# A change to a kernel

A Trainium2 kernel in raw Bass. Each change is traced through the code before it is run; then its result is given, and at the end why.

## The inputs

From the reference program:

~~~python
D_MODEL = 1024
BATCH = 1
SEQ = 512
DEPTH = 1
HEAD_DIM = 64
A_Q_HEADS = 8
A_KV_HEADS = 2
A_GROUP = A_Q_HEADS // A_KV_HEADS
B_GROUPS = ((128, 1), (512, 4), (2048, 16))
B_HEADS_PER_GROUP = 4
B_HEADS = B_HEADS_PER_GROUP * len(B_GROUPS)
GRID_W = 64
ROPE_THETA = 10000.0
Q_BLOCK = 128
N_EXPERTS = 16
EXPERT_FF = 1024
EC_CAPACITY_FACTOR = 2
NORM_EPS = 1e-6
NEG_INF = -1e30
A_Q_W = A_Q_HEADS * HEAD_DIM
A_KV_W = A_KV_HEADS * HEAD_DIM
B_W = B_HEADS * HEAD_DIM
B_OUT_W = B_HEADS_PER_GROUP * HEAD_DIM
N_IN = A_Q_W + 2 * A_KV_W + 3 * B_W + 2 * D_MODEL
kernel_name = "hybrid_gqa2drope_dilated_alibi_ecmoe"
_drawn_inputs = setup_inputs
def setup_inputs(seed: int = 0) -> dict:
    key = jax.random.key(seed)
    ks = jax.random.split(key, 16)
    f32 = jnp.float32
    nrm = lambda k, shape, fan_in: jax.random.normal(k, shape, f32) * (fan_in ** -0.5)
    gain = lambda k, shape: 1.0 + 0.02 * jax.random.normal(k, shape, f32)
    return {
        "x": jax.random.normal(ks[0], (BATCH, SEQ, D_MODEL), f32),
        "norm1_g": gain(ks[1], (DEPTH, D_MODEL)),
        "w_in": nrm(ks[2], (DEPTH, D_MODEL, N_IN), D_MODEL),
        "b_gates": 0.1 * jax.random.normal(ks[3], (DEPTH, 2 * D_MODEL), f32),
        "q_norm_g": gain(ks[4], (DEPTH, HEAD_DIM)),
        "k_norm_g": gain(ks[5], (DEPTH, HEAD_DIM)),
        "w_o_a": nrm(ks[6], (DEPTH, A_Q_W, D_MODEL), A_Q_W),
        "w_o_b": nrm(ks[7], (DEPTH, B_OUT_W, D_MODEL), B_OUT_W),
        "w_out": nrm(ks[8], (DEPTH, D_MODEL, D_MODEL), D_MODEL),
        "norm2_g": gain(ks[9], (DEPTH, D_MODEL)),
        "w_router": nrm(ks[10], (DEPTH, D_MODEL, N_EXPERTS), D_MODEL),
        "w_gate": nrm(ks[11], (DEPTH, N_EXPERTS, D_MODEL, EXPERT_FF), D_MODEL),
        "w_up": nrm(ks[12], (DEPTH, N_EXPERTS, D_MODEL, EXPERT_FF), D_MODEL),
        "w_down": nrm(ks[13], (DEPTH, N_EXPERTS, EXPERT_FF, D_MODEL), EXPERT_FF),
        "normf_g": gain(ks[14], (D_MODEL,)),
    }
def setup_inputs(seed=0):
    import zlib
    import numpy as np
    out = dict(_drawn_inputs(seed))
    spreads = {}
    factors = {'norm1_g': 7.175,
     'b_gates': 7.675,
     'q_norm_g': 8.0,
     'k_norm_g': 8.0,
     'norm2_g': 3.278,
     'normf_g': 2.876}
    for name, (base, spread) in spreads.items():
        noise = np.random.default_rng([zlib.crc32(name.encode()), seed]).standard_normal(out[name].shape)
        drawn = base * np.exp(spread * noise) if base else spread * noise
        out[name] = __import__('jax').numpy.asarray(drawn.astype(out[name].dtype))
    for name, factor in factors.items():
        out[name] = (out[name] * factor).astype(out[name].dtype)
    return out
~~~

## The kernel

This version passes the check below. Parts that the changes do not touch are left out, as marked.

~~~python
import math
from contextlib import ExitStack
import numpy as np
import concourse.bass as bass
from concourse import mybir
ALU = mybir.AluOpType
ACT = mybir.ActivationFunctionType
F32 = mybir.dt.float32
F32R = mybir.dt.float32r
AX = mybir.AxisListType.X
P = 128
SEQ = 512
D = 1024
NT = SEQ // P
KC = D // P
HD = 64
A_HEADS, A_KV = 8, 2
B_GROUPS = ((128, 1), (512, 4), (2048, 16))
NG = len(B_GROUPS)
# ... lines 20 to 22 left out
NE = 16
FF = 1024
CAP = 2 * SEQ // NE
# ... lines 26 to 34 left out
COL_BV = COL_BK + B_W
COL_GA = COL_BV + B_W
COL_GB = COL_GA + D
# ... lines 38 to 43 stand in the diff
    out = [("a", i) for i in range((A_Q_W + 2 * A_KV_W) // P)]
    out += [("v", i) for i in range(B_W // P)]
    for hp in range(B_HPG // 2):
        out += [(kind, g, hp) for kind in "qk" for g in range(NG)]
    for j in range(KC):
        out += [("ga", j), ("gb", j), ("wo", j)]
    return out + [("out", i) for i in range(D // P)]
def encoder_block(nc, x, norm1_g, w_in, b_gates, q_norm_g, k_norm_g, w_o_a, w_o_b, w_out, norm2_g,
# ... lines 52 to 71 left out
    ident = sb("ident", [P], 104)
# ... lines 73 to 101 left out
    x2 = sb("x2", [NT, D], 80)
    squares2 = sb("squares2", [D], 105.5)
    h2T = sb("h2T", [2, KC, P], 96)
    aff = sb("aff", [NT, NE], 109.5)
    pos = sb("pos", [NT, NE], 109.75)
    slot_id = sb("slot_id", [CAP], 110)
    logit = sb("logit", [NT, NE], 110.25)
    w_rt = sb("w_rt", [KC, NE], 110.5)
    affT = sb("affT", [SEQ], 96)
    left = sb("left", [2, SEQ], 98)
    taken = sb("taken", [SEQ], 102)
    count = sb("count", [SEQ], 105.5)
    best = sb("best", [CAP], 111)
    HALF = KC // 2
    wslot = [sb(f"wslot{i}", [HALF, D], kib) for i, kib in
# ... lines 117 to 124 left out
    pick = sb("pick", [NT, 2, CAP], 100, F32R)
# ... lines 126 to 129 left out
    slot_rstd = sb("slot_rstd", [1], 111.25 + 1 / 32)
# ... lines 131 to 135 left out
    ssq, rstd = small[:, 32:36], small[:, 36:40]
# ... lines 137 to 139 left out
    smax, ssum, sinv = small[:, 172:176], small[:, 176:180], small[:, 180:184]
    ssq_half = small[:, 184:192]
    gq, gk = sb("gq", [HD], W0 + 70), sb("gk", [HD], W0 + 70.25)
    with ExitStack() as ctx:
        def sem(name):
            return ctx.enter_context(nc.semaphore(name))
        psum = ctx.enter_context(nc.psum_tensor("psum", [P, 8, 512], F32))
        bank = [psum[:, i, :] for i in range(8)]
# ... lines 148 to 152 left out
        tp = bank[4:8]
# ... lines 154 to 173 left out
        proj_read_dve = sem("proj_read_dve")
# ... lines 175 to 194 left out
        merged = sem("merged")
        silu_half = sem("silu_half")
        m_hi_done = sem("m_hi_done")
# ... lines 198 to 206 stand in the diff
        x2_turned = sem("x2_turned")
        h2T_act_done = sem("h2T_act_done")
        h2T_dve_done = sem("h2T_dve_done")
        w_rt_scaled = sem("w_rt_scaled")
        logits_done = sem("logits_done")
        route_turned = sem("route_turned")
        smax_done = sem("smax_done")
# ... lines 214 to 221 stand in the diff
        xin_turned = sem("xin_turned")
        xin_done = sem("xin_done")
        give_turned = sem("give_turned")
        give_done = sem("give_done")
        sig_done = sem("sig_done")
# ... lines 227 to 232 stand in the diff
        y_hi_done = sem("y_hi_done")
        y_lo_done = sem("y_lo_done")
        scattered = sem("scattered")
# ... lines 236 to 243 left out
        groups += [("gate", j, b) for j in range(KC) for b in range(2)]
        groups += [("res", p, c) for p in (0, 1) for c in range(NT)]
        groups += [("res", p, c) for p, c in ((2, 0), (2, 1), (3, 0), (3, 1), (2, 2), (3, 2), (2, 3), (3, 3))]
        g_at = {g: n for n, g in enumerate(groups)}
# ... lines 248 to 253 stand in the diff
        RES0 = g_at[("res", 0, 0)]
        N_COL = 2 * NG * 2
        N_TOK = 6 * NT
        def probs_of(u):
            return (probs_a if u < NA else probs_b)[u % 3]
        def wait_probs_free(eng, u):
            before = u - 3 if u < NA else max(u - 3, NA - 1)
            if before >= 0:
# ... lines 262 to 269 stand in the diff
        def half_at(p, matrix, h, e):
            return len(HALVES) * p + HALVES.index((matrix, h, e))
        ONCE = {3: SLOTS, 4: SLOTS + 1, 7: SLOTS + 2}
        recurring = [m for m in range(len(HALVES) * PAIRS) if m not in ONCE]
        def slot_of(m):
            return (ONCE[m], 0) if m in ONCE else divmod(recurring.index(m), SLOTS)[::-1]
        def wait_half_used(eng, m):
            slot, turn = slot_of(m)
# ... lines 278 to 284 stand in the diff
        def filled_at(plan, g):
            return next(i for i, steps in enumerate(plan) if steps >= KC * (g + 1))
        def q_of(hp, hh, g):
# ... lines 288 to 294 left out
        def wait_split(eng, n):
            eng.wait_ge(w_split, n + 1)
# ... lines 297 to 299 left out
        def wait_used(eng, n):
            kind, i = strips[n][0:2]
            if kind in "av":
                eng.wait_ge(proj_done, g_at[("tok", kind, i // 2, NT - 1)] + 1)
            elif kind in "qk":
                eng.wait_ge(proj_done, g_at[("col",) + strips[n]] + 1)
            elif kind == "wo":
                eng.wait_ge(branch_done, 2 * (i + 1))
            elif kind == "out":
                eng.wait_ge(proj_done, g_at[("res", i // 2, NT - 1)] + 1)
            else:
                eng.wait_ge(proj_done, g_at[("gate", i, int(kind == "gb"))] + 1)
        block = ctx.enter_context(nc.Block())
        @block.sync
        def _(sp):
            def load_x(c):
                sp.dma_start(x_in[:, c, :], x_t[:, c, :]).then_inc(x_tile_in[c], 16)
            def load_strip(n):
                s = strips[n]
                if n >= RING:
                    wait_split(sp, n - RING)
                raw = w_raw[:, n % RING]
                done = w_raw_in[n % RING]
                if s[0] == "wo":
                    cols = slice(P * s[1], P * (s[1] + 1))
                    sp.dma_start(raw[:, 0:OA, :], w_oa_k[:, :, cols]).then_inc(done, 16)
                    sp.dma_start(raw[:, OA:OA + OB, :], w_ob_k[:, :, cols]).then_inc(done, 16)
                    return
                if s[0] == "out":
                    sp.dma_start(raw, w_out_k[:, :, P * s[1]:P * (s[1] + 1)]).then_inc(done, 16)
# ... lines 330 to 332 left out
                elif s[0] == "k":
# ... lines 334 to 336 left out
                sp.dma_start(raw, w_in_k[:, :, col:col + P]).then_inc(done, 16)
            def load_half(m):
                p, entry = divmod(m, len(HALVES))
# ... lines 340 to 347 stand in the diff
                if n == 0:
                    load_x(1)
                if n == 1:
                    for c in range(2, NT):
                        load_x(c)
                if strips[n] in (("wo", 2), ("wo", 3), ("wo", 4)):
                    sp.wait_ge(pv_done, OA + OB)
                    load_half(strips[n][1] - 2)
                if strips[n] == ("out", 3):
                    sp.wait_ge(branch_done, 2 * KC)
                    sp.dma_start(x2[:, :, :], x_t).then_inc(x_again_in, 16)
                    sp.wait_ge(proj_done, g_at[("gate", KC - 1, 1)] + 1)
# ... lines 360 to 362 left out
            sp.wait_ge(m_lo_done, KC)
            load_half(8)
            wait_split(sp, len(strips) - 1)
            load_half(9)
            sp.wait_ge(proj_done, len(groups))
# ... lines 368 to 374 stand in the diff
                cols = slice(SEQ * f, SEQ * f + SEQ)
                sp.wait_ge(fin_done, n + 1)
                sp.dma_start(out_t[:, c, cols], fin[:, c, cols]).then_inc(out_written, 16)
            sp.wait_ge(out_written, 16 * 2 * NT)
        @block.gpsimd
        def _(pool):
            pool.memset(neg_half, -0.5).then_inc(neg_half_set, 1)
            pool.wait_ge(neg_half_set, 1)
            def power(sums, into, n, width, counted, done, first):
                pool.tensor_scalar(into, sums, 1.0 / width, EPS, ALU.mult, ALU.add).then_inc(counted, 1)
                pool.wait_ge(counted, first + 1)
                pool.tensor_tensor(into, into, neg_half[:, 0:n], ALU.pow).then_inc(done, 1)
            def rstd_of_x(c):
                pool.wait_ge(sumsq_done, c + 1)
                power(ssq[:, c:c + 1], rstd[:, c:c + 1], 1, D, ms_done, rstd_done, c)
            for c in range(NT):
                rstd_of_x(c)
            w = A_HEADS + A_KV
            for c in range(NT):
                pool.wait_ge(a_sumsq, c + 1)
# ... lines 395 to 400 stand in the diff
                pool.tensor_tensor(ssq[:, c:c + 1], ssq_half[:, 2 * c:2 * c + 1], ssq_half[:, 2 * c + 1:2 * c + 2],
                                   ALU.add).then_inc(ssq3_summed, 1)
                pool.wait_ge(ssq3_summed, c + 1)
                power(ssq[:, c:c + 1], rstd[:, c:c + 1], 1, D, ms_done, rstd3, 2 * NT + c)
        @block.scalar
        def _(act_):
            act_.dma_start(ident[:, :], identity).then_inc(ident_in, 16)
            act_.dma_start(g1_row[:, :], norm1_g[0].partition_broadcast(P)).then_inc(g1_in, 16)
            def square_x(c):
# ... lines 410 to 412 left out
                act_.activation(squares[:, :], x_in[:, c, :], ACT.Square,
                                accum_out=ssq[:, c:c + 1]).then_inc(sumsq_done, 1)
            def high_hT(c):
                act_.wait_ge(x_turned, c + 1)
                act_.activation(hT_hi[:, :, P * c:P * c + P], turned_two[c % 2], ACT.Copy).then_inc(hT_hi_done, 1)
            def split_hi(n):
# ... lines 419 to 423 left out
                act_.activation(hi, raw, ACT.Copy).then_inc(w_hi_done, 1)
            square_x(0)
            act_.dma_start(rope_in[:, :, :, :], rope).then_inc(rope_parts_in, 16)
            for dst, src in ((gq, q_norm_g), (gk, k_norm_g)):
                act_.dma_start(dst[:, :], src[0].partition_broadcast(P)).then_inc(rope_parts_in, 16)
# ... lines 429 to 444 left out
            act_.dma_start(w_rt[:, :, :], w_router[0].rearrange("(k p) e -> p k e", p=P)).then_inc(router_in, 16)
            act_.dma_start(slot_id[:, :], slots).then_inc(router_in, 16)
            def read_tok(kind, p, c):
                n = g_at[("tok", kind, p, c)]
                src = bank[bank_of[n]][:, 0:2 * P]
# ... lines 450 to 453 left out
                elif p < 2:
                    act_.activation(zA[:, c, 4 * p:4 * p + 4, :], src.rearrange("p (h d) -> p h d", d=HD),
                                    ACT.Copy).then_inc(proj_read_act, 1)
# ... lines 457 to 459 left out
            def read_turned(c):
                for b in range(3):
                    n = 3 * c + b
                    act_.wait_ge(a_turned, n + 1)
                    src = tp[n % 4][:, :].rearrange("p (h i) -> p h i", i=P)
                    cols = slice(P * c, P * c + P)
# ... lines 466 to 507 left out
            def high_col(g, hh):
                _, kind, grp, hp = col_groups[g]
                act_.wait_ge(proj_done, N_TOK + g + 1)
                src = bank[bank_of[N_TOK + g]]
# ... lines 512 to 562 left out
            for b in range(2):
                act_.wait_ge(proj_read_act, N_TOK + b + 1)
                act_.activation(stage_e[:, b, :], stage_e[:, b, :], ACT.Sigmoid,
                                bias=bg[:, KC * b:KC * b + 1]).then_inc(first_gates_open, 1)
            read_o(OA + 1)
            for j in range(KC):
                for b in range(2) if j else ():
                    n = g_at[("gate", j, b)]
                    act_.wait_ge(proj_done, n + 1)
                    act_.wait_ge(gates_used, 2 * j)
                    act_.activation(stage_e[:, b, :], bank[bank_of[n]], ACT.Sigmoid,
                                    bias=bg[:, KC * b + j:KC * b + j + 1]).then_inc(proj_read_act, 1)
                if j:
                    split_hi(at[("ga", j)] + RING)
                    split_hi(at[("gb", j)] + RING)
                act_.wait_ge(merged, j + 1)
                act_.activation(mT_hi[:, j, :], m_a[:, :], ACT.Copy).then_inc(m_hi_done, 1)
# ... lines 580 to 591 stand in the diff
                    act_.wait_ge(logits_done, c - 1)
                act_.activation(h2T[:, c % 2, 0:HALF, :],
                                tp[2 * (c % 2)][:, :].rearrange("p (k i) -> p k i", i=P), ACT.Copy)\
                    .then_inc(h2T_act_done, 1)
            def route_exp(c):
# ... lines 597 to 606 stand in the diff
                if p == 0:
                    act_.wait_ge(slot_rstd_done, 1)
                act_.activation(xin_of(p)[:, cols], bank[6 + f][:, :], ACT.Copy,
                                scale=1.0 if p else slot_rstd[:, 0:1]).then_inc(xin_read, 1)
            def high_xn(c):
                act_.activation(xn_hi[:, c, :], x2[:, c, :], ACT.Copy, scale=rstd[:, c:c + 1])\
# ... lines 613 to 618 left out
            def read_act(i):
                act_.wait_ge(act_turned, i + 1)
                act_.activation(actT[:, i % 2, :, :],
                                bank[2 * (i % 2)][:, :].rearrange("p (k i) -> p k i", i=P),
                                ACT.Copy).then_inc(actT_done, 1)
# ... lines 624 to 650 left out
            for n in range(8):
                c, f = divmod(n, 2)
                cols = slice(SEQ * f, SEQ * f + SEQ)
                act_.wait_ge(added, 8 * (PAIRS - 1) + n + 1)
                act_.activation(fin[:, c, cols], x2[:, c, cols], ACT.Square,
                                accum_out=ssq_half[:, n:n + 1]).then_inc(ssq3, 1)
        @block.tensor
        def _(pe):
# ... lines 659 to 663 left out
            def keep_clock(n, into=tp[1]):
                for _ in range(n):
                    pe.transpose(into[:, 0:P], ident[:, :], ident[:, :])
# ... lines 667 to 774 left out
            def values_a(i):
# ... lines 776 to 779 left out
                for k in range(NT):
                    for hh in range(2):
                        mm = pe.matmul(tp[2][HD * hh:HD * hh + HD, :], vA[:, k, HD * kv:HD * kv + HD],
                                       pT[:, hh, k, :], start=(k == 0), stop=(k == NT - 1))
                mm.then_inc(pv_done, 1)
            def values_b(hp):
# ... lines 786 to 792 left out
                for g in range(1, NG):
                    for c in range(NT):
                        for hh in range(2):
                            v0 = HD * (g * B_HPG + 2 * hp + hh)
                            cols = slice(P * c, P * c + P)
                            mm = pe.matmul(tp[2][HD * hh:HD * hh + HD, cols], vB[:, c, v0:v0 + HD],
# ... lines 799 to 814 left out
            pe.wait_ge(proj_read_dve, 2 * NG)
            pe.wait_ge(o_lo_done, OA)
            for hp in range(2):
# ... lines 818 to 834 left out
                if hp == 0:
                    for g in col_groups[3 * NG:]:
                        col_group(g, at[g[1:]])
                    pe.wait_ge(proj_read_dve, 2 * NG + 2)
                    values_b(0)
                    pe.wait_ge(proj_read_dve, 4 * NG)
# ... lines 841 to 843 left out
            for j in range(KC):
# ... lines 845 to 854 left out
                for b, (k0, k1) in enumerate(((0, OA), (OA, OA + OB))):
                    for k in range(k0, k1):
                        mm = split_product(tp[2 * (j % 2) + b][:, :], k - k0, k1 - k0,
# ... lines 858 to 880 stand in the diff
            for group in groups[RES0 + 1:RES0 + 13]:
                project(*group[1:])
            pe.wait_ge(w_rt_scaled, 1)
            turn_x2(0)
# ... lines 885 to 921 stand in the diff
                if p >= 2:
                    pe.wait_ge(added, 8 * (p - 1))
                cols = slice(SEQ * f, SEQ * f + SEQ)
                for c in range(NT):
                    if p == 0:
                        mm = pe.matmul(bank[6 + f][:, :], pick[:, c, :, :].bitcast(F32), x2[:, c, cols],
# ... lines 928 to 931 left out
                    for part in (xn_hi, xn_lo):
                        mm = pe.matmul(bank[6 + f][:, :], pick[:, c, :, :], part[:, c, cols],
                                       start=(c == 0 and part is xn_hi), stop=(c == NT - 1 and part is xn_lo))
                mm.then_inc(gathered, 1)
            def turn_xin(p, f):
                pe.wait_ge(xin_read, 2 * p + f + 1)
                rows = xin_of(p)[:, SEQ * f:SEQ * f + SEQ].rearrange("p (i k) -> p k i", k=HALF)
# ... lines 939 to 947 left out
            def gate_up(p, e, between=None):
                for h in range(2):
# ... lines 950 to 956 left out
                    for n, w in enumerate((w_gate, w_up)):
                        m = half_at(p, w, h, e)
                        slot = slot_of(m)[0]
                        wait_half_in(pe, m)
                        for k in range(HALF):
                            for f in range(2):
                                mm = pe.matmul(bank[2 * e + n][CAP * f:CAP * f + CAP, :],
                                               xinT[:, HALF * h + k, CAP * e:CAP * e + CAP],
                                               wslot[slot][:, k, SEQ * f:SEQ * f + SEQ],
# ... lines 966 to 971 stand in the diff
                pe.wait_ge(act_done, i + 1)
                for k in range(NT):
                    part = act[:, i % 2, :].rearrange("p (i k) -> p k i", k=NT)[:, k, :]
                    t = pe.transpose(bank[2 * (i % 2)][:, P * k:P * k + P], part, ident[:, :])
                t.then_inc(act_turned, 1)
            def down(p):
# ... lines 978 to 983 left out
                for h in range(2):
# ... lines 985 to 987 left out
                    for k in range(HALF):
                        for f in range(2):
                            for e in range(2):
                                slot = slot_of(halves[e])[0]
                                mm = pe.matmul(bank[4 + f][CAP * e:CAP * e + CAP, :],
# ... lines 993 to 995 left out
                                if k == HALF - 1 and f == 1:
                                    mm.then_inc(w_slot_used[slot], 1)
            def scatter(p, c):
                if c == 0:
                    pe.wait_ge(give_done, p + 1)
                for f in range(2):
# ... lines 1002 to 1006 left out
                    elif c or p:
                        pe.wait_ge(added, 8 * p + n - 1)
                    for part in (y_hi, y_lo):
# ... lines 1010 to 1017 stand in the diff
            keep_clock(6)
            for p in range(PAIRS):
                def scatter_before(step):
# ... lines 1021 to 1032 stand in the diff
                    gather_slots(p + 1, bank[1])
                    gather(p + 1, 0)
                turn_act(2 * p)
# ... lines 1036 to 1046 left out
        def _(dve):
            steps = [0]
            def settle(ins):
                ins.then_inc(dve_step, 1)
                steps[0] += 1
                dve.wait_ge(dve_step, steps[0])
            dve.wait_ge(g1_in, 16)
            def norm_x(c):
                dve.wait_ge(rstd_done, c + 1)
                dve.scalar_tensor_tensor(x_in[:, c, :], x_in[:, c, :], rstd[:, c:c + 1], g1_row[:, :],
                                         ALU.mult, ALU.mult).then_inc(x_normed, 1)
            def low_hT(c):
                dve.wait_ge(hT_hi_done, c + 1)
                cols = slice(P * c, P * c + P)
# ... lines 1061 to 1079 left out
            for n, g in enumerate((gq, gk)):
# ... lines 1081 to 1083 left out
                for b in range(2):
                    dst = rope_t[:, n, 1, :, :].rearrange("p c (a b i) -> p c a b i", a=2, b=2)[:, :, :, b, :]
                    src = rope_in[:, 1, :, :].rearrange("p c (a b i) -> p c a b i", a=2, b=2)[:, :, :, b, :]
# ... lines 1087 to 1204 left out
            for j in range(KC):
# ... lines 1206 to 1215 left out
                for b, m in enumerate((m_a, m_b)):
                    dve.tensor_tensor(m[:, :], stage_e[:, b, :], tp[2 * (j % 2) + b][:, :], ALU.mult)\
                        .then_inc(gates_used, 1)
                dve.wait_ge(gates_used, 2 * (j + 1))
                dve.tensor_tensor(m_a[:, :], m_a[:, :], m_b[:, :], ALU.add).then_inc(merged, 1)
# ... lines 1221 to 1223 left out
                split_lo(at[("wo", j)] + RING)
            def add_residual(p, c):
                n = g_at[("res", p, c)]
# ... lines 1227 to 1244 stand in the diff
                settle(dve.reciprocal(sinv[:, c:c + 1], ssum[:, c:c + 1]))
                dve.tensor_scalar(aff[:, c, :], logit[:, c, :], sinv[:, c:c + 1], None, ALU.mult)\
                    .then_inc(aff_done, 1)
            dve.wait_ge(router_in, 16 * 2)
            dve.wait_ge(gains_in, 16 * 3)
            dve.tensor_tensor(w_rt[:, :, :], w_rt[:, :, :], g2.unsqueeze(2).to_broadcast([P, KC, NE]),
                              ALU.mult).then_inc(w_rt_scaled, 1)
            dve.wait_ge(x_again_in, 16)
            for p in range(2):
                for group in groups[RES0 + NT * p:RES0 + NT * p + NT]:
# ... lines 1255 to 1257 left out
            for group in groups[RES0 + 8:RES0 + 13]:
                add_residual(*group[1:])
            read_h2(0)
# ... lines 1261 to 1302 stand in the diff
                dve.tensor_tensor(xinT[:, HALF * f:HALF * f + HALF, :],
                                  bank[6 + f][:, :].rearrange("p (k i) -> p k i", i=P), gain, ALU.mult)\
# ... lines 1305 to 1312 stand in the diff
            def read_give(p, src):
                dve.wait_ge(give_turned, p + 1)
                dve.tensor_copy(give[:, p % 2, :], src[:, :]).then_inc(give_done, 1)
            def activate(i):
                a = act[:, i % 2, :]
                dve.wait_ge(sig_done, i + 1)
                dve.tensor_tensor(a, a, bank[2 * (i % 2)][:, :], ALU.mult).then_inc(silu_half, 1)
                dve.wait_ge(silu_half, i + 1)
                wait_half_used(dve, half_at(i // 2, w_up, 1, i % 2))
                dve.tensor_tensor(a, a, bank[2 * (i % 2) + 1][:, :], ALU.mult).then_inc(act_done, 1)
            def low_y(p):
                for f in range(2):
                    dve.wait_ge(y_hi_done, 2 * p + f + 1)
                    cols = slice(SEQ * f, SEQ * f + SEQ)
                    dve.scalar_tensor_tensor(y_lo[:, cols], bank[4 + f][:, :], slot_aff[:, p % 2:p % 2 + 1],
                                             y_hi[:, cols].bitcast(F32), ALU.mult, ALU.subtract)\
                        .then_inc(y_lo_done, 1)
            def low_xn(c):
                dve.wait_ge(xn_hi_done, c + 1)
                dve.scalar_tensor_tensor(xn_lo[:, c, :], x2[:, c, :], rstd[:, c:c + 1],
                                         xn_hi[:, c, :].bitcast(F32), ALU.mult, ALU.subtract)\
                    .then_inc(xn_lo_done, 1)
            def add(p, tiles=range(NT)):
                for n in range(2 * tiles[0], 2 * tiles[-1] + 2):
                    c, f = divmod(n, 2)
# ... lines 1338 to 1352 stand in the diff
                    for c in range(NT):
                        low_xn(c)
# ... lines 1355 to 1360 stand in the diff
                        read_turned_xin(p + 1, f)
                    read_give(p + 1, bank[3])
                low_y(p)
            def finish(c):
                dve.wait_ge(rstd3, c + 1)
                for f in range(2):
                    cols = slice(SEQ * f, SEQ * f + SEQ)
                    dve.scalar_tensor_tensor(fin[:, c, cols], x2[:, c, cols], rstd[:, c:c + 1], gf[:, cols],
                                             ALU.mult, ALU.mult).then_inc(fin_done, 1)
            add(PAIRS - 1, range(NT - 1))
# ... lines 1371 to 1416 left out
~~~

## The check

Each version is built for the chip and then run in the instruction-level simulator with its race detector on. The run must end, and the outputs must be finite and agree with the reference within bounds. A version can fail by a data race, a semaphore race, a deadlock, NaN or inf, wrong values, a read of memory that it has not written, or a refusal by the build. The simulator fills memory that was never written with NaN and refuses most reads of bytes that still belong to an earlier tile. The race detector takes semaphore waits and drains, with what follows from them, as order. Queue order serves between TensorE's matmuls and transposes, except in the row-tile case below; on another engine it does not order a compute instruction's write after an earlier compute instruction's read, whatever the distance. It also counts as data races, when nothing orders them, two engines on one PSUM bank and 32-partition quadrant, reads included; two matmuls from different row tiles of one tiling mode into one bank and quadrant; and two Pool instructions in which different Q7 cores both read or both write the same 16 partitions, the cores being counted from each operand's start partition. A wait on an engine's compute instruction covers its earlier compute instructions. Most reads of SBUF or PSUM bytes last written under another tensor's name are refused, padding included.

## Change 1, to the kernel above

~~~diff
--- before.py
+++ after.py
@@ -38,6 +38,7 @@
 RING = 4
 SLOTS = 8
 AHEAD = 11
+PARTED = 2
 SCALE = HD ** -0.5
 SLOPES = [2.0 ** (-8.0 * (i + 1) / B_HEADS) for i in range(B_HEADS)]
 def strips_in_order():
@@ -198,9 +199,11 @@
         m_lo_done = sem("m_lo_done")
         w_slot_in = [sem(f"w_slot_in{i}") for i in range(AHEAD)]
         w_slot_used = [sem(f"w_slot_used{i}") for i in range(AHEAD)]
+        w_part_used = [sem(f"w_part_used{i}") for i in range(PARTED)]
         router_in = sem("router_in")
         gf_in = sem("gf_in")
         sumsq2 = sem("sumsq2")
+        ssq2_summed = sem("ssq2_summed")
         rstd2 = sem("rstd2")
         xn_hi_done = sem("xn_hi_done")
         xn_lo_done = sem("xn_lo_done")
@@ -214,8 +217,10 @@
         sexp_done = sem("sexp_done")
         aff_done = sem("aff_done")
         eight_taken = sem("eight_taken")
+        taken_done = sem("taken_done")
+        taken_copied = sem("taken_copied")
+        counted = sem("counted")
         pos_done = sem("pos_done")
-        pos_copied = sem("pos_copied")
         pick_done = sem("pick_done")
         gathered = sem("gathered")
         xin_read = sem("xin_read")
@@ -227,6 +232,7 @@
         act_done = sem("act_done")
         act_turned = sem("act_turned")
         actT_done = sem("actT_done")
+        rstd_gathered = sem("rstd_gathered")
         slots_gathered = sem("slots_gathered")
         slot_rstd_done = sem("slot_rstd_done")
         slot_aff_done = sem("slot_aff_done")
@@ -248,6 +254,7 @@
         bank_of = [n % 4 for n, g in enumerate(groups) if g[0] == "tok"]
         bank_of += [3, 5, 3, 5, 3, 5] + [6, 6, 0, 1, 2, 3] + [6, 6] + [i % 4 for i in range(2 * KC - 2)]
         bank_of += [i % 4 for i in range(D // P // 2 * NT)]
+        logit_bank = (0, 1, 2, 4)
         by_act = [g[0] in ("tok", "gate") for g in groups]
         NA = A_HEADS * NT
         N_RES = D // P // 2 * NT
@@ -262,8 +269,8 @@
                 eng.wait_ge(probs_turned, before + 1)
         def column(of, u):
             return of[:, u % 4:u % 4 + 1]
-        def tile_summed(eng, c):
-            eng.wait_ge(proj_read_dve, N_COL + g_at[("res", 3, c)] - RES0 + 1)
+        def tile_summed(eng, c, p=3):
+            eng.wait_ge(proj_read_dve, N_COL + g_at[("res", p, c)] - RES0 + 1)
         HALVES = [(w, h, e) for e in range(2) for h in range(2) for w in (w_gate, w_up)]
         HALVES += [(w_down, h, e) for h in range(2) for e in range(2)]
         PAIRS = NE // 2
@@ -278,7 +285,7 @@
             eng.wait_ge(w_slot_used[slot], turn + 1)
         def wait_half_in(eng, m):
             slot, turn = slot_of(m)
-            eng.wait_ge(w_slot_in[slot], 16 * (turn + 1))
+            eng.wait_ge(w_slot_in[slot], 16 * (turn + 1 + (turn > 0 and slot < PARTED)))
         col_groups = [g for g in groups if g[0] == "col"]
         A_FILL = [min(2 * NG * KC, (i + 1) * 2 * NG * KC // (NA - 1)) for i in range(NA)]
         B_FILL = [3, 6, 8, 8, 11, 14, 16, 16]
@@ -340,8 +347,15 @@
                 matrix, h, e = HALVES[entry]
                 rows = matrix[0, 2 * p + e].rearrange("(h p k) n -> h p (k n)", h=2, p=P)[h]
                 slot = slot_of(m)[0]
-                sp.dma_start(wslot[slot][:, :, :].rearrange("p k n -> p (k n)"), rows)\
-                    .then_inc(w_slot_in[slot], 16)
+                whole = wslot[slot][:, :, :].rearrange("p k n -> p (k n)")
+                if m in range(AHEAD, AHEAD + PARTED):
+                    part = HALF * D // 2
+                    sp.wait_ge(w_part_used[slot], 1)
+                    sp.dma_start(whole[:, 0:part], rows[:, 0:part]).then_inc(w_slot_in[slot], 16)
+                    wait_half_used(sp, recurring[recurring.index(m) - SLOTS])
+                    sp.dma_start(whole[:, part:], rows[:, part:]).then_inc(w_slot_in[slot], 16)
+                    return
+                sp.dma_start(whole, rows).then_inc(w_slot_in[slot], 16)
             load_x(0)
             for n in range(len(strips)):
                 load_strip(n)
@@ -368,7 +382,8 @@
             for m in (3, 4, 7, 10):
                 load_half(m)
             for m in range(AHEAD, len(HALVES) * PAIRS):
-                wait_half_used(sp, recurring[recurring.index(m) - SLOTS])
+                if m >= AHEAD + PARTED:
+                    wait_half_used(sp, recurring[recurring.index(m) - SLOTS])
                 load_half(m)
             for n in range(2 * NT):
                 c, f = divmod(n, 2)
@@ -395,6 +410,11 @@
                 power(ssqA[:, w * c:w * c + w], rstdA[:, w * c:w * c + w], w, HD, a_ms, a_rstd, c)
             for c in range(NT):
                 pool.wait_ge(sumsq2, c + 1)
+                if c == NT - 1:
+                    pool.wait_ge(sumsq2, NT + 1)
+                    pool.tensor_tensor(ssq[:, c:c + 1], ssq[:, c:c + 1], ssq_half[:, 0:1], ALU.add)\
+                        .then_inc(ssq2_summed, 1)
+                    pool.wait_ge(ssq2_summed, 1)
                 power(ssq[:, c:c + 1], rstd[:, c:c + 1], 1, D, ms_done, rstd2, NT + c)
             for c in range(NT):
                 pool.wait_ge(ssq3, 2 * c + 2)
@@ -580,12 +600,17 @@
                 split_hi(at[("wo", j)] + RING)
             for n in range(len(strips) - RING, len(strips)):
                 split_hi(n)
-            def square_x2(c):
-                tile_summed(act_, c)
-                if c:
-                    act_.wait_ge(sumsq2, c)
-                act_.activation(squares2[:, :], x2[:, c, :], ACT.Square,
-                                accum_out=ssq[:, c:c + 1]).then_inc(sumsq2, 1)
+            def square_x2(n, c, p, cols, into):
+                tile_summed(act_, c, p)
+                if n:
+                    act_.wait_ge(sumsq2, n)
+                act_.activation(squares2[:, cols], x2[:, c, cols], ACT.Square, accum_out=into).then_inc(sumsq2, 1)
+            def square_tile(c):
+                square_x2(c, c, 3, slice(0, D), ssq[:, c:c + 1])
+            def square_most(c):
+                square_x2(c, c, 2, slice(0, D - 2 * P), ssq[:, c:c + 1])
+            def square_rest(c):
+                square_x2(c + 1, c, 3, slice(D - 2 * P, D), ssq_half[:, 0:1])
             def read_h2(c):
                 act_.wait_ge(x2_turned, c + 1)
                 if c >= 2:
@@ -597,10 +622,13 @@
                 act_.wait_ge(smax_done, c + 1)
                 act_.activation(logit[:, c, :], logit[:, c, :], ACT.Exp,
                                 accum_out=ssum[:, c:c + 1]).then_inc(sexp_done, 1)
-            for step, c in ((square_x2, 0), (square_x2, 1), (read_h2, 0), (square_x2, 2), (read_h2, 1),
-                            (route_exp, 0), (read_h2, 2), (route_exp, 1), (read_h2, 3), (square_x2, 3),
-                            (route_exp, 2), (route_exp, 3)):
+            for step, c in ((square_tile, 0), (square_tile, 1), (read_h2, 0), (read_h2, 1), (square_tile, 2),
+                            (route_exp, 0), (read_h2, 2), (route_exp, 1), (read_h2, 3), (square_most, 3),
+                            (route_exp, 2), (square_rest, 3), (route_exp, 3)):
                 step(c)
+            act_.wait_ge(route_turned, 2)
+            act_.activation(pos[:, :, :], bank[2][:, 0:NT * NE].rearrange("p (c e) -> p c e", e=NE), ACT.Copy)\
+                .then_inc(taken_copied, 1)
             def read_xin(p, f):
                 act_.wait_ge(gathered, 2 * p + f + 1)
                 cols = slice(SEQ * f, SEQ * f + SEQ)
@@ -858,23 +886,25 @@
                                            [w[:, n0 % RING, k, :] for w in (w_hi, w_lo)],
                                            [t[:, k, :] for t in (oT_hi, oT_lo)])
                     mm.then_inc(branch_done, 1)
-            def turn_x2(c):
-                tile_summed(pe, c)
-                if c >= 2:
+            def turn_x2(c, p=3, k0=0, k1=KC):
+                tile_summed(pe, c, p)
+                if c >= 2 and k0 == 0:
                     pe.wait_ge(h2T_act_done, c - 1)
                     pe.wait_ge(h2T_dve_done, c - 1)
-                for k in range(KC):
+                for k in range(k0, k1):
                     t = pe.transpose(tp[2 * (c % 2) + k // HALF][:, P * (k % HALF):P * (k % HALF) + P],
                                      x2[:, c, P * k:P * k + P], ident[:, :])
                 t.then_inc(x2_turned, 1)
-            def route(c):
+            def route(c, k0=0, k1=KC):
                 pe.wait_ge(h2T_act_done, c + 1)
-                pe.wait_ge(h2T_dve_done, c + 1)
-                pe.wait_ge(proj_read_dve, N_COL + N_RES - NT + c + 1)
-                for k in range(KC):
-                    mm = pe.matmul(bank[c][:, 0:NE], h2T[:, c % 2, k, :], w_rt[:, k, :],
+                pe.wait_ge(h2T_dve_done, c + 1 + (k0 > 0))
+                if c < NT - 1:
+                    pe.wait_ge(proj_read_dve, N_COL + N_RES - NT + c + 1)
+                for k in range(k0, k1):
+                    mm = pe.matmul(bank[logit_bank[c]][:, 0:NE], h2T[:, c % 2, k, :], w_rt[:, k, :],
                                    start=(k == 0), stop=(k == KC - 1))
-                mm.then_inc(logits_done, 1)
+                if k1 == KC:
+                    mm.then_inc(logits_done, 1)
             def project(p, c):
                 tok_group(("res", p, c), at[("out", 2 * p)], (mT_hi, mT_lo))
             tok_group(groups[RES0], at[("out", 0)], (mT_hi, mT_lo), m_lo_done)
@@ -885,37 +915,48 @@
             project(3, 2)
             turn_x2(1)
             route(0)
+            turn_x2(2)
             project(2, 3)
-            turn_x2(2)
             route(1)
+            turn_x2(3, 2, 0, KC - 2)
+            route(2)
+            route(3, 0, KC - 2)
             project(3, 3)
-            turn_x2(3)
-            route(2)
-            route(3)
-            keep_clock(14)
+            keep_clock(4)
+            turn_x2(3, 3, KC - 2, KC)
+            keep_clock(4)
+            route(3, KC - 2, KC)
+            keep_clock(12)
             pe.wait_ge(aff_done, NT)
             for c in range(NT):
                 t = pe.transpose(bank[0][0:NE, P * c:P * c + P], aff[:, c, :], ident[:, :])
             t.then_inc(route_turned, 1)
-            keep_clock(18)
+            keep_clock(6)
             for n in range(CAP // 8):
                 pe.wait_ge(eight_taken, n + 1)
-                keep_clock(12)
-            keep_clock(8)
-            pe.wait_ge(pos_done, 1)
-            for c in range(NT):
-                t = pe.transpose(bank[1][:, NE * c:NE * c + NE],
-                                 count[0:NE, :].rearrange("e (i c) -> e c i", c=NT)[:, c, :], ident[0:NE, 0:NE])
-            t.then_inc(route_turned, 1)
+                keep_clock(12 if n < CAP // 8 - 1 else 2)
+            def turn_routing(src, into):
+                for c in range(NT):
+                    t = pe.transpose(into[:, NE * c:NE * c + NE],
+                                     src[0:NE, :].rearrange("e (i c) -> e c i", c=NT)[:, c, :], ident[0:NE, 0:NE])
+                t.then_inc(route_turned, 1)
+            pe.wait_ge(taken_done, 1)
+            turn_routing(taken, bank[2])
+            keep_clock(4)
+            pe.wait_ge(counted, 1)
+            turn_routing(count, bank[1])
+            def gather_rstd(into):
+                for c in range(NT):
+                    pe.wait_ge(pick_done, c + 1)
+                    mm = pe.matmul(into[:, 0:1], pick[:, c, :, :].bitcast(F32), rstd[:, c:c + 1],
+                                   start=(c == 0), stop=(c == NT - 1))
+                mm.then_inc(rstd_gathered, 1)
             def gather_slots(p, into):
-                pe.wait_ge(pick_done, p + 1)
+                pe.wait_ge(pick_done, NT + p)
                 if p:
                     pe.wait_ge(act_done, 2 * p - 1)
                 for c in range(NT):
                     mm = pe.matmul(into[:, 0:2], pick[:, c, :, :].bitcast(F32), aff[:, c, 2 * p:2 * p + 2],
-                                   start=(c == 0), stop=(c == NT - 1))
-                for c in () if p else range(NT):
-                    mm = pe.matmul(into[:, 2:3], pick[:, c, :, :].bitcast(F32), rstd[:, c:c + 1],
                                    start=(c == 0), stop=(c == NT - 1))
                 mm.then_inc(slots_gathered, 1)
             def gather(p, f):
@@ -966,6 +1007,8 @@
                                                start=(h == 0 and k == 0), stop=(h == 1 and k == HALF - 1))
                             if k == HALF - 1:
                                 mm.then_inc(w_slot_used[slot], 1)
+                            elif m < PARTED and k == HALF // 2 - 1:
+                                mm.then_inc(w_part_used[slot], 1)
                             if between is not None:
                                 between(2 * HALF * h + HALF * n + k)
             def turn_act(i):
@@ -1010,8 +1053,8 @@
                         mm = pe.matmul(bank[6 + f][:, :], give[:, p % 2, P * c:P * c + P],
                                        part[:, SEQ * f:SEQ * f + SEQ], start=(part is y_hi), stop=(part is y_lo))
                     mm.then_inc(scattered, 1)
-            keep_clock(8)
-            gather_slots(0, bank[0])
+            keep_clock(4)
+            gather_rstd(bank[0])
             gather(0, 0)
             keep_clock(5)
             turn_xin(0, 0)
@@ -1021,12 +1064,12 @@
                     if step in (3, 6, 9, 12):
                         scatter(p - 1, step // 3 - 1)
                 def first_between(step):
-                    if step == 3:
+                    if step == 5:
                         gather(0, 1)
-                    if step == 5:
+                    if step == 7:
                         turn_xin(0, 1)
-                    if step == 7:
                         turn_pick(0, bank[4])
+                        gather_slots(0, bank[5])
                 gate_up(p, 0, scatter_before if p else first_between)
                 gate_up(p, 1)
                 if p + 1 < PAIRS:
@@ -1227,18 +1270,18 @@
                 dve.wait_ge(proj_done, n + 1)
                 part = x2[:, c, 2 * P * p:2 * P * (p + 1)]
                 dve.tensor_tensor(part, part, bank[bank_of[n]][:, 0:2 * P], ALU.add).then_inc(proj_read_dve, 1)
-            def read_h2(c):
-                dve.wait_ge(x2_turned, c + 1)
-                if c >= 2:
+            def read_h2(c, n=None, k0=HALF, k1=KC):
+                dve.wait_ge(x2_turned, c + 1 if n is None else n)
+                if c >= 2 and k0 == HALF:
                     dve.wait_ge(logits_done, c - 1)
-                dve.tensor_copy(h2T[:, c % 2, HALF:KC, :],
-                                tp[2 * (c % 2) + 1][:, :].rearrange("p (k i) -> p k i", i=P))\
-                    .then_inc(h2T_dve_done, 1)
+                dve.tensor_copy(h2T[:, c % 2, k0:k1, :],
+                                tp[2 * (c % 2) + 1][:, P * (k0 - HALF):P * (k1 - HALF)]
+                                .rearrange("p (k i) -> p k i", i=P)).then_inc(h2T_dve_done, 1)
             def route_max(c):
                 dve.wait_ge(logits_done, c + 1)
-                settle(dve.tensor_reduce(smax[:, c:c + 1], bank[c][:, 0:NE], AX, ALU.max, negate=True))
+                settle(dve.tensor_reduce(smax[:, c:c + 1], bank[logit_bank[c]][:, 0:NE], AX, ALU.max, negate=True))
                 dve.wait_ge(rstd2, c + 1)
-                dve.tensor_scalar(logit[:, c, :], bank[c][:, 0:NE], smax[:, c:c + 1], rstd[:, c:c + 1],
+                dve.tensor_scalar(logit[:, c, :], bank[logit_bank[c]][:, 0:NE], smax[:, c:c + 1], rstd[:, c:c + 1],
                                   ALU.add, ALU.mult).then_inc(smax_done, 1)
             def route_norm(c):
                 dve.wait_ge(sexp_done, c + 1)
@@ -1261,42 +1304,47 @@
             add_residual(3, 2)
             read_h2(1)
             route_max(0)
+            read_h2(2)
             add_residual(2, 3)
-            read_h2(2)
             route_norm(0)
             route_max(1)
+            read_h2(3, NT, HALF, KC - 2)
+            route_norm(1)
+            route_max(2)
             add_residual(3, 3)
-            route_norm(1)
-            read_h2(3)
-            route_max(2)
             route_norm(2)
+            read_h2(3, NT + 1, KC - 2, KC)
             route_max(3)
             route_norm(3)
             dve.wait_ge(route_turned, 1)
-            settle(dve.tensor_copy(affT[0:NE, :].rearrange("e (i c) -> e c i", c=NT),
-                                   bank[0][0:NE, :].rearrange("e (c i) -> e c i", c=NT)))
-            row = affT[0:NE, :]
+            row = bank[0][0:NE, :].rearrange("e (c i) -> e i c", c=NT)
             for r in range(CAP // 8):
                 eight = best[0:NE, 8 * r:8 * r + 8]
                 settle(dve.max(eight, row))
                 nxt = left[0:NE, r % 2, :]
-                dve.match_replace(nxt, eight, row, -1.0).then_inc(eight_taken, 1)
+                into = nxt if r else nxt.rearrange("e (i c) -> e i c", c=NT)
+                dve.match_replace(into, eight, row, -1.0).then_inc(eight_taken, 1)
                 dve.wait_ge(eight_taken, r + 1)
                 row = nxt
-            settle(dve.tensor_scalar(taken[0:NE, :], row, 0.0, None, ALU.is_lt))
-            settle(dve.tensor_tensor_scan(count[0:NE, :], taken[0:NE, :], taken[0:NE, :], 0.0, ALU.add, ALU.max))
-            dve.tensor_tensor(count[0:NE, :], count[0:NE, :], taken[0:NE, :], ALU.mult).then_inc(pos_done, 1)
-            dve.wait_ge(route_turned, 2)
-            dve.tensor_copy(pos[:, :, :], bank[1][:, 0:NT * NE].rearrange("p (c e) -> p c e", e=NE))\
-                .then_inc(pos_copied, 1)
-            dve.wait_ge(pos_copied, 1)
-            def make_pick(p):
-                wide = [P, NT, 2, CAP]
+            dve.tensor_scalar(taken[0:NE, :], row, 0.0, None, ALU.is_lt).then_inc(taken_done, 1)
+            dve.wait_ge(taken_done, 1)
+            dve.tensor_tensor_scan(count[0:NE, :], taken[0:NE, :], taken[0:NE, :], 0.0, ALU.add, ALU.max)\
+                .then_inc(counted, 1)
+            dve.wait_ge(taken_copied, 1)
+            dve.wait_ge(route_turned, 3)
+            dve.tensor_tensor(pos[:, :, :], pos[:, :, :],
+                              bank[1][:, 0:NT * NE].rearrange("p (c e) -> p c e", e=NE), ALU.mult)\
+                .then_inc(pos_done, 1)
+            dve.wait_ge(pos_done, 1)
+            def make_pick(p, tiles):
+                n = tiles[-1] + 1 - tiles[0]
+                part = slice(tiles[0], tiles[-1] + 1)
+                wide = [P, n, 2, CAP]
                 place = slot_id[:, :].unsqueeze(1).unsqueeze(1).to_broadcast(wide)
-                own = pos[:, :, 2 * p:2 * p + 2].unsqueeze(3).to_broadcast(wide)
+                own = pos[:, part, 2 * p:2 * p + 2].unsqueeze(3).to_broadcast(wide)
                 if p:
                     dve.wait_ge(give_turned, p)
-                dve.tensor_tensor(pick[:, :, :, :], place, own, ALU.is_equal).then_inc(pick_done, 1)
+                dve.tensor_tensor(pick[:, part, :, :], place, own, ALU.is_equal).then_inc(pick_done, 1)
             def read_turned_xin(p, f):
                 dve.wait_ge(xin_turned, 2 * p + f + 1)
                 gain = g2_rows[:, HALF * f:HALF * f + HALF].unsqueeze(2).to_broadcast([P, HALF, P])
@@ -1305,8 +1353,6 @@
                     .then_inc(xin_done, 1)
             def read_slots(p, src):
                 dve.wait_ge(slots_gathered, p + 1)
-                if p == 0:
-                    dve.tensor_copy(slot_rstd[:, 0:1], src[:, 2:3]).then_inc(slot_rstd_done, 1)
                 for e in range(2):
                     rows = slice(CAP * e, CAP * e + CAP)
                     dve.tensor_copy(slot_aff[rows, p % 2:p % 2 + 1], src[rows, e:e + 1]).then_inc(slot_aff_done, 1)
@@ -1338,15 +1384,17 @@
                     dve.wait_ge(scattered, 8 * p + n + 1)
                     part = x2[:, c, SEQ * f:SEQ * f + SEQ]
                     dve.tensor_tensor(part, part, bank[6 + f][:, :], ALU.add).then_inc(added, 1)
-            make_pick(0)
-            read_slots(0, bank[0])
+            for c in range(NT):
+                make_pick(0, [c])
+            dve.wait_ge(rstd_gathered, 1)
+            dve.tensor_copy(slot_rstd[:, 0:1], bank[0][:, 0:1]).then_inc(slot_rstd_done, 1)
             for f in range(2):
                 read_turned_xin(0, f)
             for p in range(PAIRS):
                 if p:
                     add(p - 1)
                 if p + 1 < PAIRS:
-                    make_pick(p + 1)
+                    make_pick(p + 1, range(NT))
                 activate(2 * p)
                 if p == 0:
                     wait_half_used(dve, 4)
@@ -1355,6 +1403,7 @@
                 activate(2 * p + 1)
                 if p == 0:
                     read_give(0, bank[4])
+                    read_slots(0, bank[5])
                 if p + 1 < PAIRS:
                     read_slots(p + 1, bank[1])
                     for f in range(2):
~~~

### Trace

1. Diff inventory, in order.
- `PARTED = 2`, and new semaphores `w_part_used`, `ssq2_summed`, `taken_done`, `taken_copied`, `counted`, `rstd_gathered`; `pos_copied` goes.
- `logit_bank = (0, 1, 2, 4)`; `tile_summed` takes `p`.
- `wait_half_in` and `load_half`: slots 0 and 1 are refilled by two DMAs.
- Pool: tile 3's sum of squares comes in two pieces, from `ssq` and `ssq_half`.
- Scalar: the squares are split, the steps reordered, and bank 2 is copied into `pos`.
- PE: `turn_x2` and `route` are split for tile 3; `taken` and `count` are transposed separately into banks 2 and 1; `gather_rstd` writes bank 0 and `gather_slots(0)` writes bank 5.
- DVE: `read_h2` is split; top-8 reads bank 0 directly, with a rearranged first `match_replace`; `pos` becomes a product; `make_pick` goes by tile; `read_slots(0)` moves.

2. Weight slots. `recurring` starts 0,1,2,5,6,8,9,10, then 11,12. So m=11 is slot 0 turn 1, and m=12 is slot 1 turn 1. Slot 0 counts 16 after m=0, then two DMAs bring 48, and the wait is 16*(1+1+1)=48. Turn 2 gives 64 on both sides. Could 48 be met early? Only the full sum of both DMAs reaches 48, and the turn 2 load waits for turn 1 to be used. For turn 0, the first part DMA follows `w_part_used`, which follows PE's wait at 16. The counts are unambiguous.

3. Bytes of the early part. `part` = 4*1024/2 = 2048 elements, so k = 0,1. The increment sits on the last matmul of k = HALF//2-1 = 1 (f=1), for m<2. Matmuls complete in program order, as the Trainium skill's tensor engine page states. The second DMA waits for full use. PE's remaining reads at k=2,3 are disjoint from the first DMA.

4. Sum of squares. `sumsq2` goes 1,2,3 for tiles 0..2, 4 for `square_most(3)` and 5 for `square_rest(3)`. Pool waits 4, then 5, adds, and waits on `ssq2_summed` before `power`. Residual order places (2,3) at index 14 and (3,3) at 15. `square_most` waits for N_COL+15 and reads columns 0:768, which are p=0..2; `square_rest` waits for N_COL+16 and reads 768:1024. The late write to `ssq_half[:,0]` by Scalar follows `added`, which descends from `rstd2`.

5. Tile 3 transposes. `x2_turned` runs 1,2,3, then 4 (k 0..5) and 5 (k 6,7). Scalar reads bank 6 after 4; DVE reads k 4,5 of bank 7 after NT=4 and k 6,7 after NT+1=5. Does PE write bank 7 again while DVE reads it? The second turn waits for `proj_read_dve` N_COL+16, raised by `add_residual(3, 3)`, which follows `read_h2(3, NT, ...)` on DVE. That closes the bank conflict. `h2T_dve_done` is 4, then 5; `route(3, 0, 6)` waits for 4 and `route(3, 6, 8)` for 5.

6. Logit banks. `route(0..2)` in banks 0,1,2 wait for N_COL+13, 14, 15, the reads of residual indices 12, 13, 14 in those banks. `route(3)` uses bank 4, last read by Scalar's `read_h2(2)`, covered by `h2T_act_done >= 4`. `project(3,3)` uses bank 3 and `keep_clock` bank 5, so the open accumulation in bank 4 keeps its bits. Bank 5's DVE read is covered by `h2T_dve_done >= 3`.

7. Cycles between queues. DVE's `read_h2(2)` needs x2_turned 3 and logits_done 1; PE issues `route(0)`, then `turn_x2(2)` waiting for N_COL+14, already raised. Scalar's `route_exp(2)` needs `route_max(2)`, which precedes `add_residual(3, 3)` on DVE, and `square_rest(3)` needs that addition. DVE's `route_norm(2)` needs only `route_exp(2)`. No cycle.

8. Top-8, first trip. PE writes `bank[0][0:NE, P * c:P * c + P]` from `aff[:, c, :]`, so the token at partition i of tile c sits at column 128c+i. The input is now `row = bank[0][0:NE, :].rearrange("e (c i) -> e i c", c=NT)`: its shape is [16,128,4], and stream element t = 4i+c is token (c,i). The maximum is indifferent to order.

9. The output: `into = nxt if r else nxt.rearrange("e (i c) -> e c i", c=NT)` has shape [16,4,128]. Stream element t goes to index [t//4, t%4], at address 4*(t//4) + t%4 = t. Is that still the order the later code wants? Later readers use `rearrange("e (i c) -> e c i", c=NT)[:, c, :]` on `taken` and `count`, so token (c,i) must sit at address 4i+c.
- t=0: token (0,0) goes to address 0, right.
- t=1: token (1,0) goes to address 1, read later as token (1,0).
- t=130: token (2,32) goes to address 130, read as token (2,32).
- t=511: address 511, right.
The removed copy used "e c i" on both sides; here both sides are i-major. The rearrangement is applied once at r=0 and later rounds use plain `nxt`.

10. Effect. All 512 addresses are written, so there is no NaN, and each expert still marks 64 positions. `taken` and `count` keep token (c,i) at address 4i+c. The transposes into banks 2 and 1, `pos` and `pick` follow these positions. The gathers then use rows of `x2` and `aff` of the chosen tokens. The element counts agree at 512; the Trainium skill does not say whether such dim shapes are refused for this operation.

11. Routing tail. `taken_done` is waited on before the scan. `left[:,1]` (100 to 102 KiB) is overwritten by `pick` only after DVE's wait on `taken_done`, which closes that write after read. `route_turned` is 1, 2, 3; Scalar copies bank 2 at 2, and DVE multiplies bank 1 (its only PSUM operand) at 3 after `taken_copied`.

12. Slots. `pick_done` reaches 4 for pair 0 and 5 for pair 1, matching `NT + p`. `gather_rstd` takes bank 0 after the picks, hence after top-8. `read_slots(0, bank[5])` comes after `read_give` on DVE; the waits at the head of `down` are left out, so bank 5's release before `down(0)` cannot be settled here.

13. Weighing. The rearranged first `match_replace` likely yields finite but misrouted tokens. A shape refusal by the builder is the main alternative, and a bank 5 race in unseen lines is a smaller one. The forecast is wrong values.

Verdict before the run: it gives wrong values (chance of passing: 6 in 100).

### Result

The version failed with a data race.

~~~text
RaceCondition: Single-core race (core 0)
WRITE(pick_120) without proper synchronization with prior op READ(pick_120) which is PE instruction #2588, but this WRITE is only synchronized with PE instructions through #2587.
Prior Instruction I-4463 :  PE Matmult wait:S[pick_done]>=4 out=[dt.float32@psum_set+2560:[[4096, 128], [1, 2]]] in=[dt.float32@aff_92_set:[[64, 128], [1, 2]], dt.float32@pick_120_set:[[512, 128], [1, 128]]] start_tensor_calc=True stop_tensor_calc=False tile_size=(128, 128) tile_position=(0, 0) 
Current Instruction I-6781 : DVE TensorTensor wait:S[give_turned]>=1 out=[dt.float32r@pick_120_set:[[512, 128], [1, 512]]] in=[dt.float32@slot_id_94_set:[[64, 128], [0, 4], [0, 2], [1, 64]], dt.float32@pos_93_set+2:[[64, 128], [16, 4], [1, 2], [0, 64]]] op=AluOpType.is_equal  update:S[pick_done]++1
~~~

## Trying a fix

The message pairs DVE's pick write, waiting for `give_turned` >= 1, with PE read #2588; PE is covered only through #2587. The read writes psum+2560 = 5*512, bank 5, starts an accumulation and takes two `aff` columns: the first matmul of `gather_slots(0, bank[5])`. The write is `make_pick(1, range(NT))`. Change 1 placed the gather after `turn_pick(0, bank[4])`, whose last transpose likely raises `give_turned`, so its four matmuls fall outside that wait. A repair can put the reads before the increment; swapping the two calls does so without a new count. The same slip may threaten on DVE: `read_slots(0, bank[5])` follows `read_give`, outside anything `give_done` covers. Reading bank 5 first gives it whatever cover bank 4 has before `down(0)`.

~~~diff
--- before.py
+++ after.py
@@ -1069,6 +1069,6 @@
                     if step == 7:
                         turn_xin(0, 1)
+                        gather_slots(0, bank[5])
                         turn_pick(0, bank[4])
-                        gather_slots(0, bank[5])
                 gate_up(p, 0, scatter_before if p else first_between)
                 gate_up(p, 1)
@@ -1403,6 +1403,6 @@
                 activate(2 * p + 1)
                 if p == 0:
+                    read_slots(0, bank[5])
                     read_give(0, bank[4])
-                    read_slots(0, bank[5])
                 if p + 1 < PAIRS:
                     read_slots(p + 1, bank[1])
~~~

With the gather first, the wait for `give_turned` >= 1 covers all four matmuls, since a wait on a PE compute instruction covers earlier ones. `slots_gathered` and `give_turned` keep their counts, and the two calls wait for nothing on DVE beyond `pick_done` >= 4, already awaited, so no cycle arises. Bank 5's last DVE read now precedes `give_done`. The remaining risks are a left-out wait before `down(0)` and the rearranged first `match_replace`, which this race may have hidden and which could yield wrong values. Chance of passing: 66 in 100.

The patched version passed the check.

The run confirms that the swap on TensorE removes the reported race; the patched version was not run on a chip. The body of `turn_pick` is left out. That it raises `give_turned` is borne out by the message, in which the wait covers PE only through #2587, and by the pass after the swap. The patch cures the fault and keeps every part of change 1. It gives up only the old order of two neighbouring pairs of calls. The swap of `read_slots(0, bank[5])` and `read_give(0, bank[4])` rests on a guess at the left-out waits before `down(0)`. No run tested that hunk alone, so neither the slip it names nor its need is proven.

## Why change 1 failed

The deciding rule is the check's own: a wait on an engine's compute instruction covers its earlier compute instructions, not later ones. The Trainium skill, "TensorE: Matmul & The Clock Gate", says matmuls complete in program order, so issuing the gather before `turn_pick` cures the hazard.

Before the change, `gather_slots(0, bank[0])` stood ahead of `gather(0, 0)` and so ahead of `turn_pick`; the wait in `make_pick` covered it.

On a chip the engines are ordered only by semaphores. `pick` for pair 1 could replace pair 0's while it is read, giving wrong `slot_aff` for experts 0 and 1 (not run).

The trace in hindsight. Step 12 stopped short. It matched the `pick_done` counts, 4 and 5, which order the writes before the reads, and then looked only at banks 0 and 5. It left unasked who overwrites `pick` after the moved read. `dve.wait_ge(give_turned, p)` in `make_pick`, beside `turn_pick(0, bank[4])` standing before `gather_slots(0, bank[5])`, would have pointed to it.

Step 13 reached misrouted tokens, although steps 9 and 10 put each token at the address that the later code reads. The patched version differs only in the order of two pairs of calls, so it keeps the whole top-8 code and agrees with the reference. The second fault is refuted as a failure of this check. The lines quoted in step 9 match the diff; what failed is the forecast of step 13: both sides of the first `match_replace` are i-major, so token (c,i) lands at address 4i+c.

Even with a value fault, the race would have needed its own search; the trace left the `pick` buffer after the count.

To carry over. When a read of a reused buffer moves later on its engine, find the wait that orders the next writer of that buffer, directly or through other waits. Check that the increment it counts is carried by the moved read or by a later compute instruction of the same engine, or comes behind a wait or drain that covers the read; counts that order write before read do not settle this.
